# A change to a kernel

A Trainium2 kernel in Tile for eight cores. Each change is traced through the code before it is run; then its result is given, and at the end why.

## The inputs

From the reference program:

~~~python
D_MODEL = 1024
BATCH = 1
SEQ = 4096
DEPTH = 1
CHUNK = 64
Q_BLOCK = 128
FOX_HEADS = 8
FOX_HEAD_DIM = 64
FOX_WIDTH = FOX_HEADS * FOX_HEAD_DIM
RET_HEADS = 4
RET_HEAD_DIM = 128
RET_WIDTH = RET_HEADS * RET_HEAD_DIM
D_MIX = FOX_WIDTH + RET_WIDTH
SPLIT_SIZES = [FOX_WIDTH, FOX_WIDTH, FOX_WIDTH, FOX_WIDTH, FOX_HEADS, RET_WIDTH, RET_WIDTH, RET_WIDTH, RET_WIDTH]
D_IN = sum(SPLIT_SIZES)
ROPE_BASE = 10000.0
NORM_EPS = 1e-6
GN_EPS = 1e-5
kernel_name = "hybrid_fox_retention_block"
_drawn_inputs = setup_float32
def setup_float32(seed: int = 0) -> dict:
    key = jax.random.key(0)
    kx, kg1, kin, kfb, kout, kg2 = jax.random.split(key, 6)
    x = jax.random.normal(kx, (BATCH, SEQ, D_MODEL), jnp.float32)
    pre_norm_gain = 1.0 + 0.02 * jax.random.normal(kg1, (DEPTH, D_MODEL), jnp.float32)
    w_in = jax.random.normal(kin, (DEPTH, D_MODEL, D_IN), jnp.float32) * (D_MODEL ** -0.5)
    fox_forget_bias = jnp.linspace(1.0, 6.0, FOX_HEADS, dtype=jnp.float32)[None, :] + 0.01 * jax.random.normal(kfb, (DEPTH, FOX_HEADS), jnp.float32)
    w_out = jax.random.normal(kout, (DEPTH, D_MIX, D_MODEL), jnp.float32) * (D_MIX ** -0.5)
    post_norm_gain = 1.0 + 0.02 * jax.random.normal(kg2, (DEPTH, D_MODEL), jnp.float32)
    return {"x": x, "pre_norm_gain": pre_norm_gain, "w_in": w_in, "fox_forget_bias": fox_forget_bias, "w_out": w_out, "post_norm_gain": post_norm_gain}
def setup_float32(seed=0):
    import zlib
    import numpy as np
    out = dict(_drawn_inputs(seed))
    spreads = {}
    factors = {}
    for name, (base, spread) in spreads.items():
        noise = np.random.default_rng([zlib.crc32(name.encode()), seed]).standard_normal(out[name].shape)
        drawn = base * np.exp(spread * noise) if base else spread * noise
        out[name] = __import__('jax').numpy.asarray(drawn.astype(out[name].dtype))
    for name, factor in factors.items():
        out[name] = (out[name] * factor).astype(out[name].dtype)
    return out
def setup_inputs():
    return {k: jnp.asarray(v).astype(jnp.bfloat16) for k, v in setup_float32(0).items()}
~~~

## The kernel

This version passes the check below.

~~~python
import numpy as np
import ml_dtypes
import concourse.bass as bass
import concourse.tile as tile
from concourse import mybir
from concourse.libnrt import (
    PhysicalAddress,
    get_dma_mask_from_physical,
    logical_to_physical_core_id,
)
from concourse.kernels.custom_comms.mesh import (
    tile_mesh_allgather_device,
    tile_mesh_alltoall_device,
)
BF = mybir.dt.bfloat16
F32 = mybir.dt.float32
ACT = mybir.ActivationFunctionType
ALU = mybir.AluOpType
AX = mybir.AxisListType
GROUPS = [list(range(8))]
NP_BF = ml_dtypes.bfloat16
AXES = ("core_a", "core_b", "hbm")
VW = 68
def input_shard_spec():
    return {"x": (None, AXES, None)}
def _tables():
    lg = np.log1p(-np.exp(np.linspace(np.log(1.0 / 32), np.log(1.0 / 512), 4)))
    inv = 1.0 / (10000.0 ** (np.arange(64) / 64.0))
    ang = np.arange(4096)[:, None] * inv[None, :]
    cos, sin = np.cos(ang), np.sin(ang)
    rope = np.stack([cos, -sin, sin], 1).reshape(8, 4, 128, 3, 64).transpose(0, 2, 1, 3, 4)
    rope = np.ascontiguousarray(rope.reshape(8, 128, 768)).astype(NP_BF)
    i = np.arange(128)
    sc = 128.0 ** -0.5
    dec = np.zeros((128, 4, 4, 128))
    for h in range(4):
        for d in range(4):
            m = np.exp(lg[h] * np.abs(128 * d + i[None, :] - i[:, None]))
            if d == 0:
                m = m * ((i[:, None] // 64) <= (i[None, :] // 64))
            dec[:, h, d, :] = m * sc
    dec = dec.reshape(128, 2048).astype(NP_BF)
    loc = np.arange(512)
    qdec = np.exp(lg[:, None] * (loc[None, :] + 1.0))
    qdec = np.broadcast_to(qdec.reshape(1, 2048), (128, 2048)).astype(NP_BF)
    kdec = np.exp(lg[None, None, :] * (511.0 - (np.arange(4)[None, :, None] * 128 + i[:, None, None]))) * sc
    kdec = kdec.reshape(128, 16).astype(np.float32)
    wst = np.zeros((8, 8, 4))
    for r in range(8):
        for s in range(r):
            wst[r, s] = np.exp(lg * 512.0 * (r - 1 - s))
    wst = np.broadcast_to(wst.reshape(8, 1, 32), (8, 128, 32)).astype(np.float32)
    tri = (i[:, None] <= i[None, :]).astype(NP_BF)
    ident = np.eye(128).astype(NP_BF)
    neg = np.where(i[:, None] > i[None, :], -1e30, 0.0).astype(NP_BF)
    ones = np.ones((128, 128)).astype(NP_BF)
    blk = np.zeros((128, 2))
    blk[:64, 0] = 1
    blk[64:, 1] = 1
    cst = np.concatenate([tri, ident, neg, ones, blk.astype(NP_BF)], axis=1)
    return rope, dec, np.ascontiguousarray(qdec), kdec, np.ascontiguousarray(wst), cst
def kernel(tc, ins, outs):
    nc = tc.nc
    out = outs[0]
    rope_np, dec_np, qdec_np, kdec_np, wst_np, cst_np = _tables()
    rope_d = nc.inline_tensor(rope_np, name="ropetab")
    dec_d = nc.inline_tensor(dec_np, name="dectab")
    qdec_d = nc.inline_tensor(qdec_np, name="qdectab")
    kdec_d = nc.inline_tensor(kdec_np, name="kdectab")
    wst_d = nc.inline_tensor(wst_np, name="wsttab")
    cst_d = nc.inline_tensor(cst_np, name="csttab")
    x = ins["x"][0]
    w_in = ins["w_in"][0].rearrange("(k p) c -> p k c", p=128)
    w_out = ins["w_out"][0].rearrange("(k p) c -> p k c", p=128)
    pid = nc.sync.partition_id()
    from contextlib import ExitStack
    with ExitStack() as es:
        cp = es.enter_context(tc.sbuf_pool(name="const", bufs=1))
        wk = es.enter_context(tc.sbuf_pool(name="work", bufs=2))
        pp = es.enter_context(tc.sbuf_pool(name="pt", bufs=3))
        ps_s = es.enter_context(tc.psum_pool(name="ps_s", bufs=2))
        ps_a = es.enter_context(tc.psum_pool(name="ps_a", bufs=1))
        ps_g = es.enter_context(tc.psum_pool(name="ps_g", bufs=2))
        def T(name, shape, dt=BF, tag="", bufs=None):
            return cp.tile(shape, dt, name=name, tag=tag or name, bufs=bufs)
        xin = T("xin", [128, 4, 1024])
        cst = T("cst", [128, 514])
        g1b = T("g1b", [128, 1024])
        nc.scalar.dma_start(out=cst[:, 0:256], in_=cst_d[:, 0:256])
        for t in range(4):
            nc.sync.dma_start(out=xin[:, t, :], in_=x[t * 128:(t + 1) * 128, :])
        nc.scalar.dma_start(out=g1b[:], in_=ins["pre_norm_gain"][0:1, :].broadcast_to([128, 1024]))
        nc.scalar.dma_start(out=cst[:, 256:514], in_=cst_d[:, 256:514])
        tri, ident, neg, ones = cst[:, 0:128], cst[:, 128:256], cst[:, 256:384], cst[:, 384:512]
        def wload(name, c0, n, eng):
            t = T(name, [128, 8, n], tag="w" if n == 512 else "", bufs=4 if n == 512 else None)
            for k in ((0, 4), (4, 8)) if name == "wfv" else ((0, 8),):
                eng.dma_start(out=t[:, k[0]:k[1]], in_=w_in[:, k[0]:k[1], c0:c0 + n])
            return t
        wfv = wload("wfv", 1024, 512, nc.sync)
        wff = wload("wff", 2048, 8, nc.gpsimd)
        fbb = T("fbb", [128, 8])
        nc.gpsimd.dma_start(out=fbb[:], in_=ins["fox_forget_bias"][0:1, :].broadcast_to([128, 8]))
        wfk = wload("wfk", 512, 512, nc.sync)
        wfq = wload("wfq", 0, 512, nc.sync)
        wrk = wload("wrk", 2568, 512, nc.sync)
        rope = T("rope", [128, 4, 3, 64])
        nc.sync.dma_start(out=rope[:], in_=rope_d[bass.ds(pid, 1)].rearrange("o p (t c d) -> p (o t) c d", t=4, c=3))
        kdec = T("kdec", [128, 4, 4], F32)
        nc.sync.dma_start(out=kdec[:], in_=kdec_d[:, :].rearrange("p (t h) -> p t h", t=4))
        wst = T("wst", [128, 8, 4], F32)
        nc.sync.dma_start(out=wst[:], in_=wst_d[bass.ds(pid, 1)].rearrange("o p (r h) -> p (o r) h", r=8))
        wrv = wload("wrv", 3080, 512, nc.sync)
        wrq = wload("wrq", 2056, 512, nc.sync)
        dec = T("dec", [128, 4, 512])
        nc.sync.dma_start(out=dec[:], in_=dec_d[:, :].rearrange("p (h c) -> p h c", h=4))
        qdec = T("qdec", [128, 4, 512])
        nc.sync.dma_start(out=qdec[:], in_=qdec_d[:, :].rearrange("p (h c) -> p h c", h=4))
        wfz = wload("wfz", 1536, 512, nc.sync)
        wrz = wload("wrz", 3592, 512, nc.sync)
        wo = T("wo", [128, 8, 1024])
        nc.sync.dma_start(out=wo[:], in_=w_out)
        g2b = T("g2b", [128, 1024])
        nc.sync.dma_start(out=g2b[:], in_=ins["post_norm_gain"][0:1, :].broadcast_to([128, 1024]))
        mhalf = T("mhalf", [128, 16], F32)
        nc.vector.memset(mhalf[:], -0.5)
        def rsqrt(o, i, n):
            nc.gpsimd.tensor_tensor(out=o, in0=i, in1=mhalf[:, 0:n], op=ALU.pow)
        I32 = mybir.dt.int32
        def rsqrt_dve(o, i, n):
            yi = wk.tile([128, 4], I32, name="rsq_i")[:, 0:n]
            ya = wk.tile([128, 4], F32, name="rsq_a")[:, 0:n]
            yb = wk.tile([128, 4], F32, name="rsq_b")[:, 0:n]
            nc.vector.tensor_scalar(yi, i.bitcast(I32), 1, None, op0=ALU.logical_shift_right)
            nc.vector.tensor_scalar(yi, yi, -1, 0x5F3759DF, op0=ALU.mult, op1=ALU.add)
            y = yi.bitcast(F32)
            for it in range(3):
                nc.vector.tensor_tensor(out=ya, in0=y, in1=y, op=ALU.mult)
                nc.vector.scalar_tensor_tensor(out=yb, in0=ya, scalar=-0.5, in1=i, op0=ALU.mult, op1=ALU.mult)
                dst = o if it == 2 else y
                nc.vector.scalar_tensor_tensor(out=dst, in0=yb, scalar=1.5, in1=y, op0=ALU.add, op1=ALU.mult)
        ENG = mybir.EngineType
        es.enter_context(tc.manual_schedule(engines={ENG.PE, ENG.Activation, ENG.DVE, ENG.Pool}))
        xT = T("xT", [128, 8, 512])
        KT = T("KT", [128, 8, 512])
        QT = T("QT", [128, 8, 512])
        nc.gpsimd.memset(QT[64:128].rearrange("p r c -> p (r c)").bitcast(F32), 0.0)
        v_send = T("v_send", [128, 8, 4, VW], tag="vsz")
        one32 = T("one32", [128, 32], F32)
        nc.vector.memset(one32[:], 1.0)
        pf = ps_a.tile([128, 4, 8], F32, name="acc0")
        nc.vector.memset(pf[:], 0.0)
        warm = T("warm", [128, 1], F32)
        nc.scalar.activation(warm[:], one32[:, 0:1], ACT.Square)
        ring = {"wide": True, "n": 0}
        def gtile(shape, dt=F32):
            ring["n"] += 1
            if ring["wide"] and ring["n"] % 2:
                return ps_s.tile(shape, dt, name="st")
            return ps_g.tile(shape, dt, name="g")
        def proj_mm(p, w, t, ks=range(8)):
            for k in ks:
                nc.tensor.matmul(p[:], lhsT=xT[:, k, t * 128:(t + 1) * 128], rhs=w[:, k, :], start=(k == 0), stop=(k == 7))
        def proj_nat(w, t):
            p = gtile([128, 512], F32)
            proj_mm(p, w, t)
            return p
        def norm_stat(t):
            ssq = wk.tile([128, 1], F32, name="ssq", bufs=4)
            if t != 1:
                sq = wk.tile([128, 1024], BF, name="sq", bufs=1)
                nc.scalar.activation(sq[:], xin[:, t, :], ACT.Square, accum_out=ssq[:])
            else:
                sqv = wk.tile([128, 1024], BF, name="y")
                nc.vector.scalar_tensor_tensor(out=sqv[:], in0=xin[:, t, :], scalar=1.0, in1=xin[:, t, :], op0=ALU.mult, op1=ALU.mult, accum_out=ssq[:])
            return ssq
        def norm_rstd(ssq):
            ms = wk.tile([128, 1], F32, name="ms", bufs=4)
            nc.vector.tensor_scalar(ms[:], ssq[:], 1.0 / 1024, 1e-6, op0=ALU.mult, op1=ALU.add)
            rstd = wk.tile([128, 1], F32, name="rstd", bufs=4)
            rsqrt(rstd[:], ms[:], 1)
            return rstd
        def norm_scale(t, rstd):
            xs = wk.tile([128, 1024], BF, name="xs")
            nc.vector.scalar_tensor_tensor(out=xs[:], in0=xin[:, t, :], scalar=rstd[:], in1=g1b[:], op0=ALU.mult, op1=ALU.mult)
            return xs
        def norm_tr(t, xs):
            pt = gtile([128, 8, 128], BF)
            for k in range(8):
                nc.tensor.transpose(pt[:, k, :], xs[:, k * 128:(k + 1) * 128], ident)
            nc.scalar.copy(out=xT[:, :, t * 128:(t + 1) * 128], in_=pt[:])
        def v_tile(t):
            for k in range(8):
                nc.tensor.matmul(pf[:, t, :], lhsT=xT[:, k, t * 128:(t + 1) * 128], rhs=wff[:, k, :], start=False, stop=(k == 7), skip_group_check=True)
            p = proj_nat(wfv, t)
            nc.vector.tensor_copy(out=v_send[:, :, t, 0:64], in_=p[:].rearrange("p (h d) -> p h d", h=8))
        sqs = [norm_stat(t) for t in (0, 1, 2, 3)]
        rstds = [norm_rstd(q) for q in sqs[:2]]
        xs0 = norm_scale(0, rstds[0])
        xs1 = norm_scale(1, rstds[1])
        rstds += [norm_rstd(q) for q in sqs[2:]]
        norm_tr(0, xs0)
        norm_tr(1, xs1)
        xs2 = norm_scale(2, rstds[2])
        v_tile(0)
        norm_tr(2, xs2)
        xs3 = norm_scale(3, rstds[3])
        norm_tr(3, xs3)
        nc.gpsimd.memset(v_send[:, :, :, 64:VW], 1.0)
        nc.gpsimd.memset(KT[64:128].rearrange("p r c -> p (r c)").bitcast(F32), 0.0)
        nc.gpsimd.memset(KT[64:66, :, :], 1.0)
        for t in range(1, 4):
            v_tile(t)
        fl = T("fl", [128, 4, 8], F32)
        nc.vector.tensor_tensor(out=fl[:], in0=pf[:], in1=fbb[:].unsqueeze(1).broadcast_to([128, 4, 8]), op=ALU.add)
        fa = T("fa", [128, 32], F32)
        flf = fl[:].rearrange("p t h -> p (t h)")
        nc.scalar.activation(fa[:], flf, ACT.Abs)
        fe = T("fe", [128, 32], F32)
        nc.scalar.activation(fe[:], fa[:], ACT.Exp, scale=-1.0)
        fln = T("fln", [128, 32], F32)
        nc.scalar.activation(fln[:], fe[:], ACT.Ln, bias=1.0)
        logf = T("logf", [128, 4, 8], F32)
        nc.vector.scalar_tensor_tensor(out=logf[:].rearrange("p t h -> p (t h)"), in0=flf, scalar=0.0, in1=fln[:], op0=ALU.min, op1=ALU.subtract)
        lf_th = logf[:].rearrange("p t h -> p h t")
        nc.vector.tensor_copy(out=v_send[:, :, :, 65], in_=lf_th)
        nc.vector.tensor_tensor(out=v_send[:, :, :, 66], in0=lf_th, in1=v_send[:, :, :, 65], op=ALU.subtract)
        Vr = T("Vr", [128, 32, VW])
        tile_mesh_alltoall_device(tc, Vr[:].rearrange("p (r t) c -> p r (t c)", r=8), v_send[:].rearrange("p r t c -> p r (t c)"), replica_groups=GROUPS)
        for which, w in ((1, wfk), (0, wfq)):
            qk_send = T(f"qk_send{which}", [64, 8, 512], tag="big", bufs=2)
            for m in range(4):
                p = gtile([128, 512], F32)
                for k in range(8):
                    nc.tensor.matmul(p[:], lhsT=w[:, k, m * 128:(m + 1) * 128], rhs=xT[:, k, :], start=(k == 0), stop=(k == 7))
                sc = 1.0 if which else 0.125
                nc.scalar.activation(qk_send[:, 2 * m, :], p[0:64, :], ACT.Copy, scale=sc)
                nc.vector.tensor_scalar(qk_send[:, 2 * m + 1, :], p[64:128, :], sc, None, op0=ALU.mult)
            tile_mesh_alltoall_device(tc, (KT if which else QT)[0:64], qk_send[:], replica_groups=GROUPS)
        qT = T("qT", [128, 4, 512])
        kT = T("kT", [128, 4, 512])
        kd = T("kd", [128, 4, 512], tag="kdz")
        rv = T("rv", [128, 4, 512])
        def rope_mul(which, t, p):
            pb = wk.tile([128, 4, 2, 64], BF, name="pb")
            nc.scalar.copy(out=pb[:].rearrange("p h c d -> p (h c d)"), in_=p[:])
            a = wk.tile([128, 4, 2, 64], BF, name="rota")
            bb = wk.tile([128, 4, 2, 64], BF, name="rotb")
            nc.vector.tensor_tensor(out=a[:].rearrange("p h c d -> p (h c) d"), in0=pb[:].rearrange("p h c d -> p (h c) d"), in1=rope[:, t, 0:1, :].broadcast_to([128, 8, 64]), op=ALU.mult)
            for c in range(2):
                nc.vector.tensor_tensor(out=bb[:, :, c, :], in0=pb[:, :, 1 - c, :], in1=rope[:, t, 1 + c:2 + c, :].broadcast_to([128, 4, 64]), op=ALU.mult)
            rot = wk.tile([128, 512], BF, name="rot")
            nc.vector.tensor_tensor(out=rot[:], in0=a[:].rearrange("p h c d -> p (h c d)"), in1=bb[:].rearrange("p h c d -> p (h c d)"), op=ALU.add)
            if which:
                for h in range(4):
                    nc.vector.tensor_scalar(kd[:, t, h * 128:(h + 1) * 128], rot[:, h * 128:(h + 1) * 128], kdec[:, t, h:h + 1], None, op0=ALU.mult)
            return rot
        def ret_tr(which, t, rot, eng):
            pt = gtile([128, 4, 128], BF)
            for h in range(4):
                nc.tensor.transpose(pt[:, h, :], rot[:, h * 128:(h + 1) * 128], ident)
            dst = (kT if which else qT)[:, :, t * 128:(t + 1) * 128]
            if eng == "act":
                nc.scalar.copy(out=dst, in_=pt[:])
            else:
                nc.vector.tensor_copy(out=dst, in_=pt[:])
        pn = ps_a.tile([128, 3, 32], F32, name="acc0")
        hl = T("hl", [128, 2, 32])
        rows = T("rows", [64, 128])
        negc = T("negc", [128, 32], F32)
        cg = T("cg", [128, 32], F32)
        def c_mm():
            pc = gtile([128, 2, 32], F32)
            nc.vector.memset(pc[:], 0.0)
            for a, m in ((0, tri), (1, ones)):
                for c in (65, 66):
                    nc.tensor.matmul(pc[:, a, :], lhsT=m, rhs=Vr[:, :, c], start=False, stop=(c == 66), skip_group_check=True)
            cc = T("cc", [128, 2, 32], F32)
            nc.vector.tensor_copy(out=cc[:], in_=pc[:])
            incl = T("incl", [128, 32], F32)
            nc.vector.tensor_tensor_scan(out=incl[:], data0=one32[:], data1=cc[:, 1, :], initial=0.0, op0=ALU.mult, op1=ALU.add)
            nc.vector.tensor_tensor(out=cg[:], in0=incl[:], in1=cc[:, 1, :], op=ALU.subtract)
            nc.vector.tensor_tensor(out=cg[:], in0=cg[:], in1=cc[:, 0, :], op=ALU.add)
            nc.vector.tensor_scalar(negc[:], cg[:], -1.0, None, op0=ALU.mult)
        def qk_prod(r):
            prod = wk.tile([64, 2, 512], BF, name="xs")
            nc.vector.tensor_tensor(out=prod[:], in0=QT[0:64, r:r + 2, :], in1=KT[0:64, r:r + 2, :], op=ALU.mult)
            return prod
        def qk_norm_mm(col, r, prod):
            for i in range(8):
                nc.tensor.matmul(pn[:, col, 4 * r + i:4 * r + i + 1], lhsT=prod[:, i // 4, (i % 4) * 128:(i % 4 + 1) * 128], rhs=ones[0:64, 0:1], start=False, stop=True, skip_group_check=True)
        def r_rows():
            rr = T("rr", [128, 32], F32)
            nc.vector.tensor_tensor(out=rr[:], in0=cg[:], in1=pn[:, 0, :], op=ALU.subtract)
            nc.vector.tensor_copy(out=hl[:, 0, :], in_=rr[:])
            nc.vector.tensor_tensor(out=hl[:, 1, :], in0=rr[:], in1=hl[:, 0, :], op=ALU.subtract)
        def r_put():
            pr = gtile([64, 128], BF)
            nc.tensor.transpose(pr[:], hl[:].rearrange("p a j -> p (a j)"), ident)
            nc.vector.tensor_copy(out=rows[:], in_=pr[:])
            for a in range(2):
                nc.sync.dma_start(
                    out=QT[64 + a:65 + a].rearrange("o r (t i) -> o (r t) i", t=4),
                    in_=rows[32 * a:32 * a + 32, :])
        e_all = T("e_all", [128, 8, 512], tag="w", bufs=4)
        prev = None
        for t in range(4):
            rot = rope_mul(1, t, proj_nat(wrk, t))
            if prev is not None:
                ret_tr(1, t - 1, prev, "dve")
            prev = rot
            p = proj_nat(wrv, t)
            nc.scalar.copy(out=rv[:, t, :], in_=p[:])
        pe = ps_a.tile([128, 4, 128], F32, name="acc1")
        nc.vector.memset(pe[:], 0.0)
        nc.vector.memset(pn[:], 0.0)
        def e_mm():
            for t in range(4):
                for h in range(4):
                    nc.tensor.matmul(pe[:, h, :], lhsT=kd[:, t, h * 128:(h + 1) * 128], rhs=rv[:, t, h * 128:(h + 1) * 128], start=False, stop=(t == 3), skip_group_check=True)
            e_send = T("e_send", [128, 512])
            nc.scalar.copy(out=e_send[:], in_=pe[:].rearrange("p h d -> p (h d)"))
            tile_mesh_allgather_device(tc, e_all[:], e_send[:], "R p f -> S p R f", replica_groups=GROUPS)
        p = proj_nat(wrq, 0)
        ret_tr(1, 3, prev, "act")
        e_mm()
        rot = rope_mul(0, 0, p)
        c_mm()
        p = proj_nat(wrq, 1)
        ret_tr(0, 0, rot, "act")
        pr0 = qk_prod(0)
        pr2 = qk_prod(2)
        qk_norm_mm(0, 0, pr0)
        qk_norm_mm(0, 2, pr2)
        pr4 = qk_prod(4)
        pr6 = qk_prod(6)
        rot = rope_mul(0, 1, p)
        p = proj_nat(wrq, 2)
        qk_norm_mm(0, 4, pr4)
        qk_norm_mm(0, 6, pr6)
        r_rows()
        ret_tr(0, 1, rot, "act")
        rot = rope_mul(0, 2, p)
        r_put()
        p = proj_nat(wrq, 3)
        ret_tr(0, 2, rot, "act")
        rot3 = rope_mul(0, 3, p)
        ring["wide"] = False
        o_recvs = [None] * 4
        def units(b):
            solo, pairs = [], []
            for j in range(32):
                rj, tj = divmod(j, 4)
                rm = rj if tj <= b else rj + 1
                if rm > 7:
                    continue
                (solo if rm < 4 else pairs).append((j, rm))
            us = [[(j, rm, 0)] for j, rm in solo]
            for i in range(0, len(pairs), 2):
                us.append([(j, rm, 4 * a) for a, (j, rm) in enumerate(pairs[i:i + 2])])
            return us
        def attention(b):
            acc0 = ps_a.tile([128, 4, 65], F32, name="acc0")
            acc1 = ps_a.tile([128, 4, 65], F32, name="acc1")
            nc.vector.memset(acc0[:], 0.0)
            nc.vector.memset(acc1[:], 0.0)
            accs = (acc0, acc1)
            pend = []
            def av(unit, P):
                for j, rm, off in unit:
                    sh = off if rm < 4 else off - 4
                    for r in range(rm, 8):
                        c0 = (r + sh) * 128
                        nc.tensor.matmul(accs[r // 4][:, r % 4, :], lhsT=P[:, c0:c0 + 128], rhs=Vr[:, j, 0:65], start=False, stop=(j == 4 * r + b), skip_group_check=True)
            def qk(unit):
                st = ps_s.tile([128, 1024], F32, name="st")
                P = pp.tile([128, 1024], BF, name="P")
                for j, rm, off in unit:
                    rj, tj = divmod(j, 4)
                    sh = off if rm < 4 else off - 4
                    lhs = KT[:, rj, tj * 128:(tj + 1) * 128]
                    for hf in range(2):
                        r0, r1 = max(rm, 4 * hf), 4 * hf + 4
                        if r0 >= r1:
                            continue
                        diag = tj == b and r0 <= rj < r1
                        nc.tensor.matmul(st[:, (r0 + sh) * 128:(r1 + sh) * 128], lhsT=lhs, rhs=QT[:, r0:r1, b * 128:(b + 1) * 128], start=True, stop=not diag, skip_group_check=True)
                        if diag:
                            nc.tensor.matmul(st[:, (rj + sh) * 128:(rj + sh + 1) * 128], lhsT=ident, rhs=neg, start=False, stop=True, skip_group_check=True)
                for j, rm, off in unit:
                    sh = off if rm < 4 else off - 4
                    c0, c1 = (rm + sh) * 128, (8 + sh) * 128
                    nc.scalar.activation(P[:, c0:c1], st[:, c0:c1], ACT.Exp, bias=negc[:, j:j + 1])
                return P
            for u in units(b):
                P = qk(u)
                pend.append((u, P))
                if len(pend) > 2:
                    av(*pend.pop(0))
                yield sum(8 - rm for _, rm, _ in u) * 102
            for i, a in enumerate(pend):
                if i < len(pend) - 1:
                    av(*a)
                    yield 300
                else:
                    av(*a)
            o_send = wk.tile([128, 8, 64], BF, name="o_send")
            for hf in range(2):
                rec = wk.tile([128, 4], F32, name="rec")
                nc.vector.reciprocal(rec[:], accs[hf][:, :, 64])
                nc.vector.tensor_tensor(out=o_send[:, 4 * hf:4 * hf + 4, :], in0=accs[hf][:, :, 0:64], in1=rec[:].unsqueeze(2).broadcast_to([128, 4, 64]), op=ALU.mult)
            o_recv = T(f"o_recv{b}", [128, 8, 64])
            tile_mesh_alltoall_device(tc, o_recv[:], o_send[:], replica_groups=GROUPS)
            o_recvs[b] = o_recv
        szr = T("szr", [128, 4, 512], tag="kdz")
        szf = T("szf", [128, 4, 512], tag="vsz")
        mixT = T("mixT", [128, 8, 512], tag="w", bufs=4)
        scd = T("scd", [128, 4, 1280], tag="p12")
        soff = (0, 512, 896, 1152)
        qg = T("qg", [128, 4, 512])
        ew = e_all
        def gate(w, g, t):
            p = gtile([128, 512], F32)
            proj_mm(p, w, t, range(0, 4))
            yield ("mid", 1050)
            proj_mm(p, w, t, range(4, 8))
            th = wk.tile([128, 512], BF, name="th")
            nc.scalar.activation(th[:], p[:], ACT.Tanh, scale=0.5)
            nc.vector.scalar_tensor_tensor(out=g[:, t, :], in0=th[:], scalar=1.0, in1=p[:], op0=ALU.add, op1=ALU.mult)
            yield 1050
        def to_mixT(src, e0, t):
            pt = gtile([128, 4, 128], BF)
            for h in range(4):
                nc.tensor.transpose(pt[:, h, :], src[:, h * 128:(h + 1) * 128], ident)
            nc.vector.tensor_copy(out=mixT[:, e0:e0 + 4, t * 128:(t + 1) * 128], in_=pt[:])
        def ret_out(t, res):
            p = gtile([128, 4, 128], F32)
            nc.vector.memset(p[:], 0.0)
            for h in range(4):
                for a in range(t + 1):
                    nc.tensor.matmul(p[:, h, :], lhsT=scd[:, h, soff[a] + (t - a) * 128:soff[a] + (t - a + 1) * 128], rhs=rv[:, a, h * 128:(h + 1) * 128], start=False, stop=False, skip_group_check=True)
                nc.tensor.matmul(p[:, h, :], lhsT=qg[:, h, t * 128:(t + 1) * 128], rhs=ew[:, 0, h * 128:(h + 1) * 128], start=False, stop=True, skip_group_check=True)
                if h == 1:
                    yield ("mid", (t + 2) * 130)
            oret = wk.tile([128, 4, 128], F32, name="oret")
            nc.vector.tensor_copy(out=oret[:], in_=p[:])
            st6 = wk.tile([128, 4, 6], F32, name="st6")
            mv = wk.tile([128, 4, 2], F32, name="mv")
            for h in range(4):
                nc.vector.bn_stats(st6[:, h, :], oret[:, h, :])
            for h in range(4):
                nc.vector.bn_aggr(mv[:, h, :], st6[:, h, :])
            ve = wk.tile([128, 4], F32, name="ve")
            nc.vector.tensor_scalar(ve[:], mv[:, :, 1], 1.0, 1e-5, op0=ALU.mult, op1=ALU.add)
            rs = wk.tile([128, 4], F32, name="rs")
            rsqrt_dve(rs[:], ve[:], 4)
            on = wk.tile([128, 512], BF, name="on")
            for h in range(4):
                nc.vector.tensor_scalar(on[:, h * 128:(h + 1) * 128], oret[:, h, :], mv[:, h, 0:1], rs[:, h:h + 1], op0=ALU.subtract, op1=ALU.mult)
            mr = wk.tile([128, 512], BF, name="mr")
            nc.vector.scalar_tensor_tensor(out=mr[:], in0=on[:], scalar=0.5, in1=szr[:, t, :], op0=ALU.mult, op1=ALU.mult)
            res.append(mr)
            yield (t + 2) * 130
        ov = out[0].rearrange("(r t p) d -> t p r d", r=8, t=4)
        def gather_y(t, y):
            y_all = T("y_all", [128, 7, 1024], tag="big", bufs=2)
            with tc.collective(replica_groups=GROUPS, shared_outs=[y_all[:]], sems=1, alternate_barrier_sems=True) as cc:
                (recv,) = cc.sems
                for arm in tc.SwitchCoreId([ENG.Pool, ENG.SP], n=128):
                    rank = arm.logical % 8
                    base = arm.logical - rank
                    phys = [logical_to_physical_core_id(base + r, arm.node_id_4) for r in range(8)]
                    if rank == 0:
                        nc.sync.dma_start(out=ov[t][:, 0], in_=y[:])
                        cc.wait_entry_barrier(synchronizes=[y_all[:]])
                        cc.wait_inc(recv, sum(bin(get_dma_mask_from_physical(s, phys[0])).count("1") for s in phys[1:]), acquire=[y_all[:]])
                        nc.sync.dma_start(out=ov[t][:, 1:8], in_=y_all[:])
                    else:
                        dst = PhysicalAddress.from_phys(phys[0], node_id=arm.node_id_4)
                        cc.remote_dma(y_all[:, rank - 1, :], y[:], remote_sem=recv, pid=dst.pnc, routing_id=dst.rid, dma_engine_mask=get_dma_mask_from_physical(phys[rank], phys[0]))
        def out_tile(t):
            mf = wk.tile([128, 512], BF, name="mr")
            nc.vector.scalar_tensor_tensor(out=mf[:], in0=o_recvs[t][:].rearrange("p h d -> p (h d)"), scalar=0.5, in1=szf[:, t, :], op0=ALU.mult, op1=ALU.mult)
            to_mixT(mf, 0, t)
            yield 260
            ph = []
            ss2 = wk.tile([128, 2], F32, name="ss2")
            for n in range(2):
                p = gtile([128, 512], F32)
                for e in (4, 5, 6, 7, 0, 1, 2, 3):
                    nc.tensor.matmul(p[:], lhsT=mixT[:, e, t * 128:(t + 1) * 128], rhs=wo[:, e, n * 512:(n + 1) * 512], start=(e == 4), stop=(e == 3))
                    if e == 7:
                        yield 1050
                sq = wk.tile([128, 512], BF, name="sq", bufs=1)
                nc.scalar.activation(sq[:], p[:], ACT.Square, accum_out=ss2[:, n:n + 1])
                ph.append(p)
                yield 1050
            ms = wk.tile([128, 1], F32, name="ms", bufs=4)
            nc.vector.tensor_tensor(out=ms[:], in0=ss2[:, 0:1], in1=ss2[:, 1:2], op=ALU.add)
            nc.vector.tensor_scalar(ms[:], ms[:], 1.0 / 1024, 1e-6, op0=ALU.mult, op1=ALU.add)
            rstd = wk.tile([128, 1], F32, name="rstd", bufs=4)
            rsqrt_dve(rstd[:], ms[:], 1)
            y = wk.tile([128, 1024], BF, name="y")
            for n in range(2):
                yt = wk.tile([128, 512], F32, name="yt", bufs=1)
                s = slice(n * 512, (n + 1) * 512)
                nc.vector.scalar_tensor_tensor(out=yt[:], in0=ph[n][:], scalar=rstd[:], in1=g2b[:, s], op0=ALU.mult, op1=ALU.mult)
                nc.vector.tensor_tensor(out=y[:, s], in0=yt[:], in1=xin[:, t, s], op=ALU.add)
            gather_y(t, y)
        def fillers():
            ret_tr(0, 3, rot3, "dve")
            yield 260
            for h in range(4):
                nc.vector.tensor_tensor(out=qg[:, h], in0=qT[:, h], in1=qdec[:, h], op=ALU.mult)
                for a in range(4):
                    n = (4 - a) * 128
                    p = gtile([128, 512], F32)
                    nc.tensor.matmul(p[:, 0:n], lhsT=kT[:, h, a * 128:(a + 1) * 128], rhs=qT[:, h, a * 128:512], start=True, stop=True)
                    nc.vector.tensor_tensor(out=scd[:, h, soff[a]:soff[a] + n], in0=p[:, 0:n], in1=dec[:, h, 0:n], op=ALU.mult)
                    yield n / 1.95
            for c in range(4):
                r2 = slice(2 * c, 2 * c + 2)
                nc.vector.tensor_tensor(out=ew[:, r2].rearrange("p r (h d) -> p (r h) d", h=4), in0=e_all[:, r2].rearrange("p r (h d) -> p (r h) d", h=4), in1=wst[:, r2].rearrange("p r h -> p (r h)").unsqueeze(2).broadcast_to([128, 8, 128]), op=ALU.mult)
                yield 0
            for n in (4, 2, 1):
                nc.vector.tensor_tensor(out=ew[:, 0:n, :], in0=ew[:, 0:n, :], in1=ew[:, n:2 * n, :], op=ALU.add)
                yield 0
            mr = []
            for t in range(4):
                yield from gate(wrz, szr, t)
                yield from ret_out(t, mr)
                yield from gate(wfz, szf, t)
                if t:
                    to_mixT(mr[t - 1], 4, t - 1)
                    state["ret"] = t - 1
                yield 260
            to_mixT(mr[3], 4, 3)
            state["ret"] = 3
            yield 260
        from collections import deque
        queue = deque([fillers()])
        todo = []
        state = {"budget": 0.0, "mid": False, "ret": -1}
        def pump():
            while state["budget"] > 0:
                if todo and not state["mid"] and state["ret"] >= todo[0]:
                    queue.appendleft(out_tile(todo.pop(0)))
                if not queue:
                    return
                d = next(queue[0], None)
                if d is None:
                    queue.popleft()
                    state["mid"] = False
                else:
                    state["mid"] = isinstance(d, tuple)
                    state["budget"] -= d[1] if state["mid"] else d
        RATIO = (0.55, 0.55, 0.55, 0.5)
        for b in range(4):
            for i, c in enumerate(attention(b)):
                if b > 0 and i == (16 if b < 3 else 20):
                    todo.append(b - 1)
                state["budget"] += c * RATIO[b]
                pump()
        ring["wide"] = True
        state["budget"] = 1e9
        pump()
        for _ in out_tile(3):
            pass
~~~

## The check

Each version is built for the chip and then run in the instruction-level simulator with its race detector on. The run must end, and the outputs must be finite and agree with the reference within bounds. A version can fail by a data race, a semaphore race, a deadlock, NaN or inf, wrong values, a read of memory that it has not written, or a refusal by the build. The simulator fills memory that was never written with NaN and refuses most reads of bytes that still belong to an earlier tile. Tile gives a tile its slot at its first write; tiles of one tag take their slots in the order in which the code first writes them, while other ready work may be reordered; a deadlock over slots is found when the kernel is built.

## Change 1, to the kernel above

~~~diff
--- before.py
+++ after.py
@@ -5,6 +5,7 @@
 from concourse import mybir
 from concourse.libnrt import (
     PhysicalAddress,
+    crosses_d2d,
     get_dma_mask_from_physical,
     logical_to_physical_core_id,
 )
@@ -149,7 +150,6 @@
         one32 = T("one32", [128, 32], F32)
         nc.vector.memset(one32[:], 1.0)
         pf = ps_a.tile([128, 4, 8], F32, name="acc0")
-        nc.vector.memset(pf[:], 0.0)
         warm = T("warm", [128, 1], F32)
         nc.scalar.activation(warm[:], one32[:, 0:1], ACT.Square)
         ring = {"wide": True, "n": 0}
@@ -191,7 +191,7 @@
             nc.scalar.copy(out=xT[:, :, t * 128:(t + 1) * 128], in_=pt[:])
         def v_tile(t):
             for k in range(8):
-                nc.tensor.matmul(pf[:, t, :], lhsT=xT[:, k, t * 128:(t + 1) * 128], rhs=wff[:, k, :], start=False, stop=(k == 7), skip_group_check=True)
+                nc.tensor.matmul(pf[:, t, :], lhsT=xT[:, k, t * 128:(t + 1) * 128], rhs=wff[:, k, :], start=(k == 0), stop=(k == 7), skip_group_check=True)
             p = proj_nat(wfv, t)
             nc.vector.tensor_copy(out=v_send[:, :, t, 0:64], in_=p[:].rearrange("p (h d) -> p h d", h=8))
         sqs = [norm_stat(t) for t in (0, 1, 2, 3)]
@@ -271,10 +271,9 @@
         cg = T("cg", [128, 32], F32)
         def c_mm():
             pc = gtile([128, 2, 32], F32)
-            nc.vector.memset(pc[:], 0.0)
             for a, m in ((0, tri), (1, ones)):
                 for c in (65, 66):
-                    nc.tensor.matmul(pc[:, a, :], lhsT=m, rhs=Vr[:, :, c], start=False, stop=(c == 66), skip_group_check=True)
+                    nc.tensor.matmul(pc[:, a, :], lhsT=m, rhs=Vr[:, :, c], start=(c == 65), stop=(c == 66), skip_group_check=True)
             cc = T("cc", [128, 2, 32], F32)
             nc.vector.tensor_copy(out=cc[:], in_=pc[:])
             incl = T("incl", [128, 32], F32)
@@ -288,7 +287,7 @@
             return prod
         def qk_norm_mm(col, r, prod):
             for i in range(8):
-                nc.tensor.matmul(pn[:, col, 4 * r + i:4 * r + i + 1], lhsT=prod[:, i // 4, (i % 4) * 128:(i % 4 + 1) * 128], rhs=ones[0:64, 0:1], start=False, stop=True, skip_group_check=True)
+                nc.tensor.matmul(pn[:, col, 4 * r + i:4 * r + i + 1], lhsT=prod[:, i // 4, (i % 4) * 128:(i % 4 + 1) * 128], rhs=ones[0:64, 0:1], start=True, stop=True, skip_group_check=True)
         def r_rows():
             rr = T("rr", [128, 32], F32)
             nc.vector.tensor_tensor(out=rr[:], in0=cg[:], in1=pn[:, 0, :], op=ALU.subtract)
@@ -312,12 +311,10 @@
             p = proj_nat(wrv, t)
             nc.scalar.copy(out=rv[:, t, :], in_=p[:])
         pe = ps_a.tile([128, 4, 128], F32, name="acc1")
-        nc.vector.memset(pe[:], 0.0)
-        nc.vector.memset(pn[:], 0.0)
         def e_mm():
-            for t in range(4):
-                for h in range(4):
-                    nc.tensor.matmul(pe[:, h, :], lhsT=kd[:, t, h * 128:(h + 1) * 128], rhs=rv[:, t, h * 128:(h + 1) * 128], start=False, stop=(t == 3), skip_group_check=True)
+            for h in range(4):
+                for t in range(4):
+                    nc.tensor.matmul(pe[:, h, :], lhsT=kd[:, t, h * 128:(h + 1) * 128], rhs=rv[:, t, h * 128:(h + 1) * 128], start=(t == 0), stop=(t == 3), skip_group_check=True)
             e_send = T("e_send", [128, 512])
             nc.scalar.copy(out=e_send[:], in_=pe[:].rearrange("p h d -> p (h d)"))
             tile_mesh_allgather_device(tc, e_all[:], e_send[:], "R p f -> S p R f", replica_groups=GROUPS)
@@ -348,36 +345,39 @@
         ring["wide"] = False
         o_recvs = [None] * 4
         def units(b):
-            solo, pairs = [], []
+            us, room = [], [0, 0]
             for j in range(32):
                 rj, tj = divmod(j, 4)
                 rm = rj if tj <= b else rj + 1
                 if rm > 7:
                     continue
-                (solo if rm < 4 else pairs).append((j, rm))
-            us = [[(j, rm, 0)] for j, rm in solo]
-            for i in range(0, len(pairs), 2):
-                us.append([(j, rm, 4 * a) for a, (j, rm) in enumerate(pairs[i:i + 2])])
+                if rm < 4:
+                    us.append([(j, rm, 0)])
+                    continue
+                n = 8 - rm
+                bank = next((k for k in range(2) if room[k] >= n), None)
+                if bank is None:
+                    us.append([])
+                    room, bank = [4, 4], 0
+                c0 = 4 * bank + 4 - room[bank]
+                us[-1].append((j, rm, c0 - rm))
+                room[bank] -= n
             return us
         def attention(b):
             acc0 = ps_a.tile([128, 4, 65], F32, name="acc0")
             acc1 = ps_a.tile([128, 4, 65], F32, name="acc1")
-            nc.vector.memset(acc0[:], 0.0)
-            nc.vector.memset(acc1[:], 0.0)
             accs = (acc0, acc1)
             pend = []
             def av(unit, P):
-                for j, rm, off in unit:
-                    sh = off if rm < 4 else off - 4
+                for j, rm, sh in unit:
                     for r in range(rm, 8):
                         c0 = (r + sh) * 128
-                        nc.tensor.matmul(accs[r // 4][:, r % 4, :], lhsT=P[:, c0:c0 + 128], rhs=Vr[:, j, 0:65], start=False, stop=(j == 4 * r + b), skip_group_check=True)
+                        nc.tensor.matmul(accs[r // 4][:, r % 4, :], lhsT=P[:, c0:c0 + 128], rhs=Vr[:, j, 0:65], start=(j == 0 and r % 4 == 0), stop=(j == 4 * r + b), skip_group_check=True)
             def qk(unit):
                 st = ps_s.tile([128, 1024], F32, name="st")
                 P = pp.tile([128, 1024], BF, name="P")
-                for j, rm, off in unit:
+                for j, rm, sh in unit:
                     rj, tj = divmod(j, 4)
-                    sh = off if rm < 4 else off - 4
                     lhs = KT[:, rj, tj * 128:(tj + 1) * 128]
                     for hf in range(2):
                         r0, r1 = max(rm, 4 * hf), 4 * hf + 4
@@ -387,8 +387,7 @@
                         nc.tensor.matmul(st[:, (r0 + sh) * 128:(r1 + sh) * 128], lhsT=lhs, rhs=QT[:, r0:r1, b * 128:(b + 1) * 128], start=True, stop=not diag, skip_group_check=True)
                         if diag:
                             nc.tensor.matmul(st[:, (rj + sh) * 128:(rj + sh + 1) * 128], lhsT=ident, rhs=neg, start=False, stop=True, skip_group_check=True)
-                for j, rm, off in unit:
-                    sh = off if rm < 4 else off - 4
+                for j, rm, sh in unit:
                     c0, c1 = (rm + sh) * 128, (8 + sh) * 128
                     nc.scalar.activation(P[:, c0:c1], st[:, c0:c1], ACT.Exp, bias=negc[:, j:j + 1])
                 return P
@@ -397,13 +396,11 @@
                 pend.append((u, P))
                 if len(pend) > 2:
                     av(*pend.pop(0))
-                yield sum(8 - rm for _, rm, _ in u) * 102
+                n = sum(8 - rm for _, rm, _ in u)
+                yield n * 102, n * 107 + 60 * len(u)
             for i, a in enumerate(pend):
-                if i < len(pend) - 1:
-                    av(*a)
-                    yield 300
-                else:
-                    av(*a)
+                yield 600, 1000
+                av(*a)
             o_send = wk.tile([128, 8, 64], BF, name="o_send")
             for hf in range(2):
                 rec = wk.tile([128, 4], F32, name="rec")
@@ -421,13 +418,14 @@
         ew = e_all
         def gate(w, g, t):
             p = gtile([128, 512], F32)
-            proj_mm(p, w, t, range(0, 4))
-            yield ("mid", 1050)
-            proj_mm(p, w, t, range(4, 8))
+            for k in (0, 2, 4):
+                proj_mm(p, w, t, range(k, k + 2))
+                yield ("mid", 525)
+            proj_mm(p, w, t, range(6, 8))
             th = wk.tile([128, 512], BF, name="th")
             nc.scalar.activation(th[:], p[:], ACT.Tanh, scale=0.5)
             nc.vector.scalar_tensor_tensor(out=g[:, t, :], in0=th[:], scalar=1.0, in1=p[:], op0=ALU.add, op1=ALU.mult)
-            yield 1050
+            yield 525
         def to_mixT(src, e0, t):
             pt = gtile([128, 4, 128], BF)
             for h in range(4):
@@ -435,13 +433,12 @@
             nc.vector.tensor_copy(out=mixT[:, e0:e0 + 4, t * 128:(t + 1) * 128], in_=pt[:])
         def ret_out(t, res):
             p = gtile([128, 4, 128], F32)
-            nc.vector.memset(p[:], 0.0)
             for h in range(4):
                 for a in range(t + 1):
-                    nc.tensor.matmul(p[:, h, :], lhsT=scd[:, h, soff[a] + (t - a) * 128:soff[a] + (t - a + 1) * 128], rhs=rv[:, a, h * 128:(h + 1) * 128], start=False, stop=False, skip_group_check=True)
+                    nc.tensor.matmul(p[:, h, :], lhsT=scd[:, h, soff[a] + (t - a) * 128:soff[a] + (t - a + 1) * 128], rhs=rv[:, a, h * 128:(h + 1) * 128], start=(a == 0), stop=False, skip_group_check=True)
                 nc.tensor.matmul(p[:, h, :], lhsT=qg[:, h, t * 128:(t + 1) * 128], rhs=ew[:, 0, h * 128:(h + 1) * 128], start=False, stop=True, skip_group_check=True)
-                if h == 1:
-                    yield ("mid", (t + 2) * 130)
+                if h < 3:
+                    yield ("mid", (t + 2) * 66)
             oret = wk.tile([128, 4, 128], F32, name="oret")
             nc.vector.tensor_copy(out=oret[:], in_=p[:])
             st6 = wk.tile([128, 4, 6], F32, name="st6")
@@ -460,53 +457,80 @@
             mr = wk.tile([128, 512], BF, name="mr")
             nc.vector.scalar_tensor_tensor(out=mr[:], in0=on[:], scalar=0.5, in1=szr[:, t, :], op0=ALU.mult, op1=ALU.mult)
             res.append(mr)
-            yield (t + 2) * 130
+            yield (t + 2) * 66
         ov = out[0].rearrange("(r t p) d -> t p r d", r=8, t=4)
-        def gather_y(t, y):
-            y_all = T("y_all", [128, 7, 1024], tag="big", bufs=2)
-            with tc.collective(replica_groups=GROUPS, shared_outs=[y_all[:]], sems=1, alternate_barrier_sems=True) as cc:
-                (recv,) = cc.sems
+        def gather_y(t, y, s):
+            w = s.stop - s.start
+            y_all = T("y_all", [128, 7, w], tag="big", bufs=2)
+            with tc.collective(replica_groups=GROUPS, shared_outs=[y_all[:]], sems=2, alternate_barrier_sems=True) as cc:
                 for arm in tc.SwitchCoreId([ENG.Pool, ENG.SP], n=128):
                     rank = arm.logical % 8
                     base = arm.logical - rank
                     phys = [logical_to_physical_core_id(base + r, arm.node_id_4) for r in range(8)]
+                    adr = [PhysicalAddress.from_phys(p, node_id=arm.node_id_4) for p in phys]
+                    mask = [get_dma_mask_from_physical(p, phys[0]) for p in phys]
+                    far = [int(crosses_d2d(a.pnc, adr[0].pnc)) for a in adr]
                     if rank == 0:
-                        nc.sync.dma_start(out=ov[t][:, 0], in_=y[:])
+                        nc.sync.dma_start(out=ov[t][:, 0, s], in_=y[:, s])
                         cc.wait_entry_barrier(synchronizes=[y_all[:]])
-                        cc.wait_inc(recv, sum(bin(get_dma_mask_from_physical(s, phys[0])).count("1") for s in phys[1:]), acquire=[y_all[:]])
-                        nc.sync.dma_start(out=ov[t][:, 1:8], in_=y_all[:])
+                        for grp in range(2):
+                            cores = [r for r in range(1, 8) if far[r] == grp]
+                            if not cores:
+                                continue
+                            runs = []
+                            for r in cores:
+                                if runs and runs[-1][1] == r:
+                                    runs[-1][1] = r + 1
+                                else:
+                                    runs.append([r, r + 1])
+                            cc.wait_inc(cc.sems[grp], sum(bin(mask[r]).count("1") for r in cores), acquire=[y_all[:, a - 1:e - 1] for a, e in runs])
+                            for a, e in runs:
+                                nc.sync.dma_start(out=ov[t][:, a:e, s], in_=y_all[:, a - 1:e - 1])
                     else:
-                        dst = PhysicalAddress.from_phys(phys[0], node_id=arm.node_id_4)
-                        cc.remote_dma(y_all[:, rank - 1, :], y[:], remote_sem=recv, pid=dst.pnc, routing_id=dst.rid, dma_engine_mask=get_dma_mask_from_physical(phys[rank], phys[0]))
+                        cc.remote_dma(y_all[:, rank - 1, :], y[:, s], remote_sem=cc.sems[far[rank]], pid=adr[0].pnc, routing_id=adr[0].rid, dma_engine_mask=mask[rank])
         def out_tile(t):
+            last = t == 3
             mf = wk.tile([128, 512], BF, name="mr")
+            p0 = [gtile([128, 512], F32) for _ in range(2)] if last else None
+            def half(p, n, es):
+                for e in es:
+                    nc.tensor.matmul(p[:], lhsT=mixT[:, e, t * 128:(t + 1) * 128], rhs=wo[:, e, n * 512:(n + 1) * 512], start=(e == 4), stop=(e == 3))
+            if last:
+                for n in range(2):
+                    half(p0[n], n, (4, 5, 6, 7))
             nc.vector.scalar_tensor_tensor(out=mf[:], in0=o_recvs[t][:].rearrange("p h d -> p (h d)"), scalar=0.5, in1=szf[:, t, :], op0=ALU.mult, op1=ALU.mult)
             to_mixT(mf, 0, t)
             yield 260
             ph = []
             ss2 = wk.tile([128, 2], F32, name="ss2")
             for n in range(2):
-                p = gtile([128, 512], F32)
-                for e in (4, 5, 6, 7, 0, 1, 2, 3):
-                    nc.tensor.matmul(p[:], lhsT=mixT[:, e, t * 128:(t + 1) * 128], rhs=wo[:, e, n * 512:(n + 1) * 512], start=(e == 4), stop=(e == 3))
-                    if e == 7:
-                        yield 1050
+                if last:
+                    p = p0[n]
+                else:
+                    p = gtile([128, 512], F32)
+                    for es in ((4, 5), (6, 7), (0, 1)):
+                        half(p, n, es)
+                        yield ("mid", 525)
+                half(p, n, (0, 1, 2, 3) if last else (2, 3))
                 sq = wk.tile([128, 512], BF, name="sq", bufs=1)
                 nc.scalar.activation(sq[:], p[:], ACT.Square, accum_out=ss2[:, n:n + 1])
                 ph.append(p)
-                yield 1050
+                yield ("mid", 525)
             ms = wk.tile([128, 1], F32, name="ms", bufs=4)
             nc.vector.tensor_tensor(out=ms[:], in0=ss2[:, 0:1], in1=ss2[:, 1:2], op=ALU.add)
             nc.vector.tensor_scalar(ms[:], ms[:], 1.0 / 1024, 1e-6, op0=ALU.mult, op1=ALU.add)
             rstd = wk.tile([128, 1], F32, name="rstd", bufs=4)
-            rsqrt_dve(rstd[:], ms[:], 1)
+            (rsqrt if last else rsqrt_dve)(rstd[:], ms[:], 1)
             y = wk.tile([128, 1024], BF, name="y")
             for n in range(2):
                 yt = wk.tile([128, 512], F32, name="yt", bufs=1)
                 s = slice(n * 512, (n + 1) * 512)
                 nc.vector.scalar_tensor_tensor(out=yt[:], in0=ph[n][:], scalar=rstd[:], in1=g2b[:, s], op0=ALU.mult, op1=ALU.mult)
                 nc.vector.tensor_tensor(out=y[:, s], in0=yt[:], in1=xin[:, t, s], op=ALU.add)
-            gather_y(t, y)
+                if last:
+                    gather_y(t, y, s)
+            if not last:
+                gather_y(t, y, slice(0, 1024))
         def fillers():
             ret_tr(0, 3, rot3, "dve")
             yield 260
@@ -539,7 +563,7 @@
             yield 260
         from collections import deque
         queue = deque([fillers()])
-        todo = []
+        todo, queued = [], set()
         state = {"budget": 0.0, "mid": False, "ret": -1}
         def pump():
             while state["budget"] > 0:
@@ -554,12 +578,18 @@
                 else:
                     state["mid"] = isinstance(d, tuple)
                     state["budget"] -= d[1] if state["mid"] else d
-        RATIO = (0.55, 0.55, 0.55, 0.5)
+        RATIO = 0.55
+        state["budget"] = 3500.0
+        pump()
         for b in range(4):
-            for i, c in enumerate(attention(b)):
-                if b > 0 and i == (16 if b < 3 else 20):
+            since = 0.0
+            for pe_ns, act_ns in attention(b):
+                fill = max(RATIO * pe_ns, act_ns - pe_ns)
+                since += pe_ns + fill
+                if b > 0 and since > 13000 and b - 1 not in queued:
+                    queued.add(b - 1)
                     todo.append(b - 1)
-                state["budget"] += c * RATIO[b]
+                state["budget"] += fill
                 pump()
         ring["wide"] = True
         state["budget"] = 1e9
~~~

### Trace

**Step 1. Hunks in order.**
- Import: `crosses_d2d` added.
- `pf`, `pc`, `pn`, `pe`: memsets removed, `start` set on matmuls; e_mm loops swapped. Tags acc0, acc1, g.
- `units`/`attention`: items packed by bank in `st`; accumulator memsets removed, `start=(j == 0 and r % 4 == 0)`; yields are now pairs.
- `gate`, `ret_out`: more "mid" yields; `start=(a == 0)`.
- `gather_y`: column slice, two semaphores, runs per group; tag big.
- `out_tile`: last tile starts early, "mid" yields, GpSimd rsqrt, two gathers.
- Pump: initial budget 3500, `fill`, insertion by `since > 13000`.

**Step 2. PSUM groups in pf, pc, pn, pe.** Does a later `start=True` destroy an earlier column group? The Trainium skill's PSUM page says that `first_mm` clears bits over the bank, not data. In `v_tile` the eight k for one t run together, so t=0 is finished when t=1 clears. `pc` finishes c=66 before a=1. Each `pn` column is one matmul. `e_mm` now has h outside, so each h finishes first. All read columns are written.

**Step 3. Accumulators.** j=0 has rm=0 for every b, and its unit is the first. At r=0 the bank of acc0 is cleared and at r=4 that of acc1; r=1,2,3 find clear bits and overwrite. Later j add. 4·65·4 = 1040 bytes lie in one bank. This is the page's idiom of one `first_mm` per bank on disjoint columns.

**Step 4. Packing.** For b=1 the solos have n = 8,8, four 7, four 6, four 5. Then four n=4 items make two units (c0=0 and 4), four n=3 make two units (room [1,1]), four n=2 fill one (c0=0,2,4,6), four n=1 take c0=0..3 of one. No item crosses a bank. The `neg` matmul directly follows its own matmul, so its bits are set. `av` reads column `(r+sh)*128`, exactly what Exp wrote.

**Step 5. gather_y.** For w=512, `y_all` is smaller than the big slot. Near and far runs together cover ranks 1 to 7, and each semaphore has one wait whose count is the popcount of that group's masks. `mask` also evaluates the pair (phys[0], phys[0]), and `crosses_d2d` has an unseen body; nothing is concluded from them.

**Step 6. Which tiles of tag "mr" live together?** `wk` has bufs=2. `mr = wk.tile([128, 512], BF, name="mr")` in `ret_out` and `mf = wk.tile([128, 512], BF, name="mr")` in `out_tile` share the two slots. In `fillers`, `ret_out(t)` writes mr[t], then `gate(wfz, szf, t)` runs, and only then `to_mixT(mr[t - 1], 4, t - 1)` reads mr[t-1]. So between the end of `ret_out(t)` and that read, mr[t-1] and mr[t] fill both slots. May `out_tile` be inserted there? The test is `todo and not state["mid"] and state["ret"] >= todo[0]`. The final yield of `ret_out` is a plain number, so mid is False there. The schedule must be computed.

**Step 7. Filler costs.** Prelude: 260 + 4·(512+384+256+128)/1.95 = 2885.6; seven yields of 0. Loop t: 2100 + 4·66(t+2) + 2100 + 260 = 4988, 5252, 5516 for t = 0, 1, 2. Cumulative: 7873.6 after t=0, 13125.6 after t=1. In t=1, ret becomes 0 when the generator passes 12865.6. In t=2 the first gate ends at 15225.6; `ret_out(2)` yields at 15489.6, 15753.6, 16017.6 (all mid) and 16281.6 (not mid).

**Step 8. Budget.** `fill` is 56.1·n, except the last packed unit (max(224.4, 20+240) = 260) and the two tail yields (400 each). For b=0: n sums to 120, so 56.1·116 + 260 + 800 = 7567.6; with 3500 the total is 11067.6. For b=1, `since` grows 158.1 per n: at cumulative n=78 it is 12331.8, at 83 it is 13122.3. So `todo.append(0)` happens at the unit reaching n=83.

**Step 9. Pump in b=1.** The pump stops at the first yield whose cumulative cost reaches the total budget.
- n=78: budget 15443.4, stop at 15489.6, mid.
- n=83: todo=[0]; budget 15723.9, mid blocks insertion, stop at 15753.6, mid.
- n=88: budget 16004.4, stop at 16017.6, mid.
- first packed unit, n=8: budget 16453.2; the generator finishes `ret_out(2)`, writes mr[2], yields at 16281.6 with mid False. 171.6 remains, so the loop repeats: todo[0]=0, ret=0, and `queue.appendleft(out_tile(0))` runs.

mr[0] has been read (ret=0); mr[1] and mr[2] have not.

**Step 10. Does out_tile(0) wait for ever?** Its first DVE instruction writes mf, the next tile of tag mr, which needs the slot of mr[1]. That slot is freed by the transposes in `to_mixT(mr[1], 4, 1)`. These are emitted only after out_tile(0) ends and `gate(wfz, szf, 2)` is done. On PE, listed in `manual_schedule`, the transposes of mf come earlier and wait for mf. Could reordering save it? The `pt` tiles of both `to_mixT` calls share tag "g" (wide is False), whose first writes keep code order, so the pt of mf must be written first. The cycle is mf write → release of mr[1] → transposes of mr[1] → transposes of mf → mf write.

**Step 11. Was the same point reached in the old code?** There, insertion at i=16 of b=1 sees budget 6897+5834.4 = 12731.4, the filler standing at 12845.6 with ret=-1. Insertion comes only after `to_mixT(mr[0])`, with just mr[1] live. So the old order leaves a slot free; the new yields and budget remove that.

**Step 12. Remaining places.** In out_tile(3), p0 takes one st and one g, pt the other ring's next slot; two slots each suffice. The GpSimd rsqrt uses SBUF operands only. `o_recvs[b-1]` is set before b starts.

**Step 13. Weighing.** The PSUM rewrite and the packing hold. The slot cycle follows from fixed build-time arithmetic, is independent of run timing, and should be met when the kernel is built. The expected failure is a deadlock over tag "mr".

Verdict before the run: it deadlocks (chance of passing: 5 in 100).

### Result

The version deadlocked.

~~~text
concourse.bass_interp.DeadlockException: Deadlock detected!
Tile mr_1485 (needed by I-1486, InstTensorScalarPtr from kernel.py::501) is waiting for a slot of tag 'mr' (without tag= or offset=, a tile's tag is its name) of pool 'work' (bufs=2); all of that tag's slots are held by mr_1209, mr_1483.
If the tiles on a line above must be live at the same time, raise bufs= for their tag or give some of them another tag.
Core 0, ins I-1488, InstMatmult from kernel.py::432 deadlocked waiting for instruction I-1486, InstTensorScalarPtr from kernel.py::501 to complete in instruction I-1488
Core 0, ins I-1489, InstMatmult from kernel.py::432 deadlocked waiting for instruction I-1486, InstTensorScalarPtr from kernel.py::501 to complete in instruction I-1489
Core 0, ins I-1489, InstMatmult from kernel.py::432 deadlocked waiting for instruction I-1488, InstMatmult from kernel.py::432 to start in instruction I-1489
Core 0, ins I-1490, InstMatmult from kernel.py::432 deadlocked waiting for instruction I-1488, InstMatmult from kernel.py::432 to start in instruction I-1490
Core 0, ins I-1491, InstMatmult from kernel.py::432 deadlocked waiting for instructi
~~~

## Trying a fix

Steps 6, 9 and 10 found it: mr_1485 is mf of out_tile(0), written by I-1486; holders mr_1209 and mr_1483 are mr[1] and mr[2]; I-1488 is mf's first transpose. mf needs a slot outside tag mr. Tag rot has equal size and is idle then.

~~~diff
--- before.py
+++ after.py
@@ -491,5 +491,5 @@
         def out_tile(t):
             last = t == 3
-            mf = wk.tile([128, 512], BF, name="mr")
+            mf = wk.tile([128, 512], BF, name="rot")
             p0 = [gtile([128, 512], F32) for _ in range(2)] if last else None
             def half(p, n, es):
~~~

The last rot tile is read by the first filler, before any out_tile, so mf never waits for a later transpose; at most mr[t-1] and mr[t] then share tag mr. No SBUF is added, which matters: the printed tiles total about 207.4 of 208 KiB, too little room for a third 1 KiB slot. What remains is a fault the deadlock hid, in the two-semaphore gather or the packed PSUM groups. Chance of passing: 84 in 100.

The patched version passed the check.

The run confirms that moving `mf` off tag `mr` cures the cycle for the check. The patched version was not run on a chip. `mf` now shares slots with the `rot` tiles, whose last readers are emitted before any `out_tile`, so no part of the change is given up. The two-semaphore gather and the packed units passed as part of the whole version, not singly; the code shows no other place to mend.

## Why change 1 failed

The deciding rule comes from the check's text: tiles of one tag are first written in code order. With every slot of the tag held, a first write waits for the last reader of a held tile.

The first kernel also let `mf` share tag `mr`. It was protected because `out_tile(0)` was inserted only after `to_mixT` of mr[0], when mr[1] alone was unread.

On a chip nothing shows, because the build stops first.

On a chip. The build stops while the instructions are being ordered, so no program exists and nothing reaches a chip.

The trace in hindsight. Steps 6 to 10 decided it: recounted, the filler costs, the budget of 16453.2 and the insertion after `ret_out(2)` hold.

Step 11 is loose in "insertion at i=16 of b=1 sees budget 6897+5834.4 = 12731.4". That is the budget when `todo.append(0)` runs, before unit 16 is added. Its pump has 6897 + 6171 = 13068.0, runs `to_mixT` of mr[0], and stops at 13105.6; the insertion follows in a later pump. Its conclusion stands.

Steps 2 to 4 are supported by the patched version, which keeps those hunks and passes as a whole. Step 5 left the body of `crosses_d2d` and the self-mask open; the patched version keeps both, so the check accepted them.

To carry over. When a change moves the points at which one generator may be interleaved with another, count for each shared tile tag the tiles still unread at every point where the insertion test holds. If the inserted code needs one more slot than is free, and the freeing reads come after it in engine order, the build deadlocks.
